# A change to a kernel

A Trainium2 kernel in raw Bass for eight cores. Each change is traced through the code before it is run; then its result is given, and at the end why.

## The inputs

From the reference program:

~~~python
D_MODEL = 1024
BATCH = 8
SEQ = 2048
DEPTH = 1
GRID_W = 64
CTX_LEN = 256
LRU_WIDTH = 1024
LRU_HEADS = 8
LRU_HEAD_DIM = LRU_WIDTH // LRU_HEADS
LRU_C = 8.0
CONV_WIDTH = 4
CONV_PAD_LEFT = 2
CONV_PAD_RIGHT = CONV_WIDTH - 1 - CONV_PAD_LEFT
FOURIER_WIDTH = 512
FOURIER_GROUPS = 4
FOURIER_GROUP_DIM = FOURIER_WIDTH // FOURIER_GROUPS
N_BRANCHES = 2
IN_COLS = 2 * LRU_WIDTH + FOURIER_WIDTH + N_BRANCHES * D_MODEL
D_FF = 4 * D_MODEL
N_MOD = 6
EPS = 1e-6
POS_MAX_PERIOD = 10000.0
def setup_inputs(seed: int = 0) -> dict:
    key = jax.random.key(seed)
    ks = jax.random.split(key, 24)
    f32 = jnp.float32
    nrm = lambda k, shape, fan_in: jax.random.normal(k, shape, f32) * (fan_in ** -0.5)
    u = jax.random.uniform(ks[12], (DEPTH, 2, LRU_WIDTH), f32, minval=0.9, maxval=0.999)
    s = u ** (1.0 / LRU_C)
    lam = jnp.log(s) - jnp.log1p(-s)
    return {
        "x": jax.random.normal(ks[0], (BATCH, SEQ, D_MODEL), f32),
        "c": jax.random.normal(ks[1], (BATCH, D_MODEL), f32),
        "ctx": jax.random.normal(ks[2], (BATCH, CTX_LEN, D_MODEL), f32),
        "c_ctx": jax.random.normal(ks[3], (D_MODEL,), f32),
        "w_mod": nrm(ks[4], (DEPTH, D_MODEL, N_MOD * D_MODEL), D_MODEL),
        "b_mod": 0.01 * jax.random.normal(ks[5], (DEPTH, N_MOD * D_MODEL), f32),
        "g_mix": 1.0 + 0.05 * jax.random.normal(ks[6], (DEPTH, D_MODEL), f32),
        "w_in": nrm(ks[7], (DEPTH, D_MODEL, IN_COLS), D_MODEL),
        "conv_w": nrm(ks[8], (DEPTH, CONV_WIDTH, LRU_WIDTH), CONV_WIDTH),
        "conv_b": 0.01 * jax.random.normal(ks[9], (DEPTH, LRU_WIDTH), f32),
        "w_a": nrm(ks[10], (DEPTH, 2, LRU_HEADS, LRU_HEAD_DIM, LRU_HEAD_DIM), LRU_HEAD_DIM),
        "b_a": 0.01 * jax.random.normal(ks[11], (DEPTH, 2, LRU_WIDTH), f32),
        "w_x": nrm(ks[13], (DEPTH, 2, LRU_HEADS, LRU_HEAD_DIM, LRU_HEAD_DIM), LRU_HEAD_DIM),
        "b_x": 0.01 * jax.random.normal(ks[14], (DEPTH, 2, LRU_WIDTH), f32),
        "lam": lam,
        "w_lru_out": nrm(ks[15], (DEPTH, LRU_WIDTH, D_MODEL), LRU_WIDTH),
        "w_f_out": nrm(ks[16], (DEPTH, FOURIER_WIDTH, D_MODEL), FOURIER_WIDTH),
        "w_out": nrm(ks[17], (DEPTH, D_MODEL, D_MODEL), D_MODEL),
        "g_mlp": 1.0 + 0.05 * jax.random.normal(ks[18], (DEPTH, D_MODEL), f32),
        "w1": nrm(ks[19], (DEPTH, D_MODEL, D_FF), D_MODEL),
        "w2": nrm(ks[20], (DEPTH, D_FF, D_MODEL), D_FF),
        "g_final": 1.0 + 0.05 * jax.random.normal(ks[21], (D_MODEL,), f32),
    }
~~~

## The kernel

This version passes the check below. Parts that the changes do not touch are left out, as marked.

~~~python
import math
import numpy as np
import ml_dtypes
from contextlib import ExitStack
import concourse.bass as bass
import concourse.mybir as mybir
from concourse.bass_utils import run_bass_kernel_spmd
F32 = mybir.dt.float32
BF16 = mybir.dt.bfloat16
AF = mybir.ActivationFunctionType
ALU = mybir.AluOpType
T = 2048
D = 1024
CT = 256
TL = CT + T
XL = TL + CT
EPS = 1e-6
NV = 176
GMOD1, GMOD1C, GMOD2, HGT1 = 0, 8, 16, 24
HBA, HBX, HCS, NQ, QQ, EPSC = 32, 48, 64, 80, 81, 82
V_C, V_CC, V_BM, V_GMIX, V_GMLP, V_CW, V_CB, V_BA, V_BX, V_LAM, V_GF = 0, 8, 16, 64, 72, 80, 112, 120, 136, 152, 168
XOFF = [0] + [CT + b * 512 for b in range(4)]
BLEN = [CT, 512, 512, 512, 512]
DOFF = [XOFF, [T] + [b * 512 for b in range(4)]]
BO = (2, 3, 0, 1)
SUMS = (0, 4, 8, 10, 12, 16)
# ... lines 27 to 35 stand in the diff
W1B = (0, 1, 4, 5)
W2B = (2, 3, 6)
FORD = tuple(range(8)) + tuple(range(16, 32)) + tuple(range(8, 16))
KB = 1024
def build_program():
    nc = bass.Bass("TRN2", target_bir_lowering=False)
    def din(name, shape, dt=F32):
        return nc.dram_tensor(name, shape, dt, kind="ExternalInput").ap()
    x_d = din("x", [4, 128, 8, 512])
    ctx_d = din("ctx", [128, 8, CT])
    pos_d = din("pos", [128, 384])
    vecs_d = din("vecs", [128, NV])
    wma_d = din("wma", [4, 128, 8, 512])
    wmb_d = din("wmb", [16, 128, 2, 8, 128])
    win_d = din("win", [20, 128, 8, 128])
    wg1_d = din("wg1", [4, 128, 2, 8, 128])
    wg2_d = din("wg2", [8, 128, 8, 128])
    wg_d = din("wg", [8, 128, 4, 128])
    wlru_d = din("wlru", [4, 128, 2, 8, 128])
    wfo_d = din("wfo", [8, 128, 4, 128])
    wout_d = din("wout", [2, 128, 4, 8, 128])
    w1_d = din("w1", [8, 128, 4, 8, 128])
    w2_d = din("w2", [8, 128, 32, 128])
    fc_d = din("fc", [128, 256], BF16)
    ct_d = din("ctab", [2, 128, 4, 512], BF16)
    st_d = din("stab", [2, 128, 4, 512], BF16)
    alt_d = din("alt", [128, 2], BF16)
    midrow_d = din("midrow", [1, 512], BF16)
    identf_d = din("identf", [128, 128], F32)
    out_d = nc.dram_tensor("out", [4, 128, 8, 512], F32, kind="ExternalOutput").ap()
    x1_d = nc.dram_tensor("x1_scr", [4, 128, 8, 512], F32, kind="Internal").ap()
    banks = [nc.alloc_psum_tensor("bank%d" % i, [128, 512], F32) for i in range(8)]
# ... lines 68 to 84 left out
    vecs = keep("vecs", [128, NV], F32)
# ... lines 86 to 138 left out
    for d in range(2):
        thr.append(at("thr%d" % d, [128, TL], F32, o))
        aa.append(at("aa%d" % d, [128, TL], F32, o + 4 * TL))
        o += 8 * TL
    mult = [at("mult%d" % d, [128, TL], BF16, o + d * 2 * TL) for d in range(2)]
    o += 4 * TL
    thi = [at("thi%d" % d, [128, TL], BF16, o + d * 2 * TL) for d in range(2)]
    o += 4 * TL
    xc1 = at("xc1", [128, XL], BF16, o)
    o += 2 * XL
    xc = [xc0, xc1]
# ... lines 150 to 208 left out
    pe_u, a_mir, v_fold, v_quad, v_umid = sem("pe_u"), sem("a_mir"), sem("v_fold"), sem("v_quad"), sem("v_umid")
    pe_z, a_z, v_z, pe_zm, a_zm = sem("pe_z"), sem("a_z"), sem("v_z"), sem("pe_zm"), sem("a_zm")
    pe_p, pe_q, pe_ny, a_p, a_ny, v_yf = sem("pe_p"), sem("pe_q"), sem("pe_ny"), sem("a_p"), sem("a_ny"), sem("v_yf")
    pe_f, v_f, p_dg = sem("pe_f"), sem("v_f"), sem("p_dg")
    pe_g, a_g, a_exp, a_sqg, a_mult = (
        sem("pe_g"), sem("a_g"), sem("a_exp"), sem("a_sqg"), sem("a_mult"))
    v_t1, v_bt, v_h, v_hs, v_yl = sem("v_t1"), sem("v_bt"), sem("v_h"), sem("v_hs"), sem("v_yl")
    pe_g2, a_g2, pe_fo, v_t2 = sem("pe_g2"), sem("a_g2"), sem("pe_fo"), sem("v_t2")
    pe_uy, a_uy, pe_mm, v_mm = sem("pe_uy"), sem("a_uy"), sem("pe_mm"), sem("v_mm")
    v_hv2 = sem("v_hv2")
    pe_g1, a_g1, pe_l, v_tm, v_mg = sem("pe_g1"), sem("a_g1"), sem("pe_l"), sem("v_tm"), sem("v_mg")
    p_xp, pe_o, v_x1, a_sq2, v_acc2 = sem("p_xp"), sem("pe_o"), sem("v_x1"), sem("a_sq2"), sem("v_acc2")
    pe_s2, a_rt2, a_rs2, v_xn2, a_h2 = sem("pe_s2"), sem("a_rt2"), sem("a_rs2"), sem("v_xn2"), sem("a_h2")
    pe_1, a_1, v_1 = sem("pe_1"), sem("a_1"), sem("v_1")
    pe_2, v_2, a_sq3, v_acc3 = sem("pe_2"), sem("v_2"), sem("a_sq3"), sem("v_acc3")
    pe_s3, a_rt3, a_rs3, v_fin = sem("pe_s3"), sem("a_rt3"), sem("a_rs3"), sem("v_fin")
    ring, place = [], {}
    def piece(kind, i, s, n):
        place[kind, i] = len(ring)
        ring.append((s, n))
    def piece4(kind, i, bs=range(4)):
        s = {"fo": v_t2, "g2": a_g2, "uy": a_uy}[kind]
        for b in bs:
            piece(kind, 4 * i + b, s, 4 * i + b + 1)
    def mods_before(h, j):
        return sum(sum(m) for m in MODS[:h]) + sum(MODS[h][:j])
    def piece_mod(h, j):
        if MODS[h][j]:
            piece("mod", mods_before(h, j), v_mm, mods_before(h, j) + 1)
    piece4("g2", 0)
    piece4("fo", 0)
    piece_mod(0, 2)
    for h in range(1, 8):
        piece4("uy", h - 1)
        if h == 7:
            piece4("uy", 7)
        piece_mod(h, 0)
        if h == 6:
            piece4("fo", 5)
        piece4("g2", h, range(2 if h == 7 else 0, 4))
        piece_mod(h, 1)
        if h != 5:
            piece4("fo", h)
        piece_mod(h, 2)
        if h == 6:
            piece4("g2", 7, range(2))
    assert mods_before(7, 2) == 16
    def g1_at(b, dc):
        return 8 * (dc // 4) + 4 * b + dc % 4 if b < 2 else 8 * b + dc
    def g1_bank(i):
        return banks[G1B[i % 6] if i < 16 else 4 + i % 2]
    def yv(h):
        return yt[:, :, h, :]
    def sp_prog(e):
        e.dma_start(out=vecs[:], in_=vecs_d).then_inc(d_vec, 16)
        e.dma_start(out=pos[:], in_=pos_d).then_inc(d_pos, 16)
        e.dma_start(out=identf[:], in_=identf_d).then_inc(d_id, 16)
        def load_x(n):
            for i in range(2):
                e.dma_start(out=xb[n][:, 4 * i:4 * i + 4, :], in_=x_d[BO[n]][:, 4 * i:4 * i + 4, :]).then_inc(d_x[n][i], 16)
        load_x(0)
        load_x(1)
        e.wait_ge(d_wf[1], 16)
        load_x(2)
        load_x(3)
        e.dma_start(out=xcb[:], in_=ctx_d).then_inc(d_ctx, 16)
        e.dma_start(out=fcm[:], in_=fc_d).then_inc(d_four, 16)
        e.dma_start(out=alt[:], in_=alt_d).then_inc(d_four, 16)
        e.dma_start(out=midrow[:], in_=midrow_d).then_inc(d_four, 16)
        e.wait_ge(a_h, AH1[3])
# ... lines 279 to 327 left out
    def pe_prog(e):
        def norm_sum(n, parts):
# ... lines 330 to 333 left out
            for q in parts:
                if 2 <= n < 4:
                    e.wait_ge(v_red, 2 * (n - 2) + q // 2 + 1)
                elif n == 4:
# ... lines 338 to 343 left out
        def in_four(n):
            for g in range(4):
# ... lines 346 to 349 left out
                elif n < 3:
                    e.wait_ge(a_mir, 4 * (n - 1) + g + 1)
                else:
                    e.wait_ge(v_fold, 2 * (g + 1))
                for k in range(8):
                    if g == 0 and n == 0:
                        e.wait_ge(v_hm, k + 1)
                    elif g == 0 and n >= 2 and k >= 6:
                        e.wait_ge(v_hm, 2 * n + k - 1)
                    elif g == 0:
# ... lines 360 to 366 left out
        def in_x(h, b):
# ... lines 368 to 370 left out
            if i >= 2:
                e.wait_ge(v_f, i - 1)
# ... lines 373 to 378 left out
            ins.then_inc(pe_f, 1)
        def conv(h, b):
# ... lines 381 to 384 left out
            e.wait_ge(v_f, max(10 * h + 5, i - 1))
            n = BLEN[b]
# ... lines 387 to 389 left out
            ins.then_inc(pe_f, 1)
        def chan_dft(n):
            g, j = n // 4, n % 4
            e.wait_ge(v_quad, 4 * (g + 1))
            if n >= 2:
                e.wait_ge(a_z if j % 2 == 0 else v_z, n // 2)
            bank = banks[6 + j % 2]
            for i in range(2):
                ts = slice((2 * j + i) * 128, (2 * j + i + 1) * 128)
                e.matmul(bank[:, i * 256:i * 256 + 128], lhsT=ue[g][:, ts], rhs=fcm[:, 0:128], start=True, stop=True)
                ins = e.matmul(bank[:, i * 256 + 128:i * 256 + 256], lhsT=uo[g][:, ts], rhs=fcm[:, 128:256],
                               start=True, stop=True)
            ins.then_inc(pe_z, 1)
        def seq_dft(n):
            g, par = n // 2, n % 2
            e.wait_ge(a_p, n) if n > 0 else e.wait_ge(a_z, 8)
            if n == 0:
                e.wait_ge(v_z, 8)
                e.wait_ge(d_tab[0], 16)
                e.wait_ge(d_tab[1], 16)
            for i in range(4):
                ins = e.matmul(banks[6][:], lhsT=Z[:, 4 * par + i, g, 0:128], rhs=ctab[:, par, i, :], start=i == 0,
                               stop=par == 1 and i == 3)
            if par == 0:
                e.wait_ge(a_zm, 1)
                ins = e.matmul(banks[6][:], lhsT=zmid[0:1, g * 128:(g + 1) * 128], rhs=midrow[0:1, :], start=False, stop=True)
            ins.then_inc(pe_p, 1)
            if n > 0:
                e.wait_ge(v_yf, 2 * n)
            for i in range(4):
                ins = e.matmul(banks[7][:], lhsT=Z[:, 4 * par + i, g, 128:256], rhs=stab[:, par, i, :], start=i == 0,
                               stop=i == 3)
            ins.then_inc(pe_q, 1)
        def seq_middle():
            e.wait_ge(a_p, 8)
            for g in range(4):
                for i in range(4):
                    e.matmul(banks[6][:, g:g + 1], lhsT=Z[:, i, g, 0:128], rhs=alt[:, 0:1], start=i == 0, stop=False)
                ins = e.matmul(banks[6][:, g:g + 1], lhsT=zmid[0:1, g * 128:(g + 1) * 128], rhs=midrow[0:1, 0:1],
                               start=False, stop=True)
            ins.then_inc(pe_ny, 1)
        def gates(h, d, b):
            p = 10 * h + 5 * d + b
            n = BLEN[b]
            if d == 0:
                e.wait_ge(v_f, 10 * h + 5 + b + 1)
                if b == 0:
                    e.wait_ge(d_wgt, 16 * (h + 1))
            for q in range(2):
                if p >= 2:
                    e.wait_ge(a_g, 2 * (p - 2) + q + 1)
                e.matmul(banks[2 * (p % 2) + q][:, 0:n], lhsT=wgt[:, 2 * q + d, :], rhs=xc[h % 2][:, XOFF[b]:XOFF[b] + n],
# ... lines 442 to 448 left out
        def gate2(dc, b):
            if b == 0:
                e.wait_ge(d_wg2, 16 * (dc + 1))
            bank = bank_for("g2", 4 * dc + b)
            for k in range(8):
                ins = e.matmul(bank[:], lhsT=wg2[:, k, :], rhs=hT[:, b, k, :], start=k == 0, stop=k == 7)
            ins.then_inc(pe_g2, 1)
        def four_out(dc, b):
            if b == 0:
                e.wait_ge(d_wfo, 16 * (dc + 1))
            bank = bank_for("fo", 4 * dc + b)
            for k in range(4):
                ins = e.matmul(bank[:], lhsT=wfo[:, k, :], rhs=yfT[:, k, b * 512:(b + 1) * 512], start=k == 0, stop=k == 3)
            ins.then_inc(pe_fo, 1)
        def in_y(h, b):
# ... lines 464 to 468 left out
            bank = bank_for("uy", 4 * h + b)
            for k in range(8):
                ins = e.matmul(bank[:], lhsT=w[:, k, :], rhs=hT[:, b, k, :], start=k == 0, stop=k == 7)
            ins.then_inc(pe_uy, 1)
        def mod_rest(h, j):
            if MODS[h][j] == 0:
                return
            i = mods_before(h, j)
            e.wait_ge(d_wmb, 16 * (i + 1))
            bank = bank_for("mod", i)
            for c in range(2):
                for k in range(8):
                    ins = e.matmul(bank[:, c:c + 1], lhsT=wmb[:, c, k, :], rhs=siluc[:, k:k + 1], start=k == 0, stop=k == 7)
            ins.then_inc(pe_mm, 1)
        def gate1(b, dcs):
            for dc in dcs:
                i = g1_at(b, dc)
                if b == 0 and dc % 2 == 0:
                    e.wait_ge(d_wg1[dc // 2], 16)
                if i >= 16:
                    e.wait_ge(a_g1, i - 1)
                elif i >= 6:
                    e.wait_ge(a_g1, i - 5)
                elif i == 2:
                    e.wait_ge(a_g, 160)
                elif i == 0:
                    e.wait_ge(v_f, 80)
                for k in range(8):
                    ins = e.matmul(g1_bank(i)[:], lhsT=wg1[dc // 4][:, dc % 4, k, :], rhs=hT[:, b, k, :], start=k == 0,
                                   stop=k == 7)
                ins.then_inc(pe_g1, 1)
# ... lines 500 to 534 left out
        def up(b, f):
# ... lines 536 to 541 left out
            elif i == 0:
# ... lines 543 to 549 left out
        def down(p, j):
# ... lines 551 to 556 left out
            elif i == 0:
# ... lines 558 to 565 left out
        def sum3(p):
            cs = PART[p]
            if p == 0:
                e.wait_ge(a_rt2, 4)
            else:
                e.wait_ge(a_rt3, p)
            e.wait_ge(v_acc3, 7 * (p + 1))
            e.matmul(banks[7][:, 0:cs.stop - cs.start], lhsT=ones[:], rhs=acc3[:, cs], start=True, stop=True).then_inc(pe_s3, 1)
        e.wait_ge(v_ones, 1)
        norm_sum(0, range(4))
        norm_sum(1, range(4))
        e.wait_ge(a_pre, 1)
        for b in range(4):
            e.wait_ge(d_wma[b], 16)
            for j in range(4):
                for k in range(8):
                    ins = e.matmul(banks[b][:, 2 * j:2 * j + 2], lhsT=wma[b][:, k, j * 128:(j + 1) * 128],
                                   rhs=siluc[:, k:16:8], start=k == 0, stop=k == 7)
            ins.then_inc(pe_mod, 1)
        in_four(0)
        in_x(0, 0)
        in_four(1)
        norm_sum(2, (2,))
        in_x(0, 1)
        in_four(2)
        in_x(0, 2)
        norm_sum(4, range(4))
        in_four(3)
        in_x(0, 3)
        in_x(0, 4)
        e.wait_ge(d_four, 48)
# ... lines 597 to 604 stand in the diff
                if h == 0:
                    in_x(1, b)
                    for n in ZX[b]:
                        chan_dft(n)
                elif b < 4:
                    in_y(h - 1, b)
            mod_rest(h, 0)
            if h == 0:
                e.wait_ge(v_umid, 4)
                e.wait_ge(v_z, 8)
                for q in range(4):
                    ins = e.matmul(banks[7][0:1, q * 128:(q + 1) * 128], lhsT=umid[:, q:q + 1], rhs=fcm[:, 0:128],
                                   start=True, stop=True)
                ins.then_inc(pe_zm, 1)
                for b in range(5):
                    conv(1, b)
                    if b % 2 == 1:
                        seq_dft(b // 2)
            elif h < 6:
                for b in range(5):
                    conv(h + 1, b)
            elif h == 6:
                for b in range(4):
                    four_out(5, b)
            for b in range(5):
                gates(h, 1, b)
                if b < 4:
                    if h == 0:
                        seq_dft(2 + b)
                    elif h < 7:
                        gate2(h, b)
                    else:
                        in_y(7, b)
            mod_rest(h, 1)
# ... lines 639 to 655 stand in the diff
                gate2(7, 3)
                gate1(0, (2, 3))
            if h != 5:
                for b in range(4):
                    four_out(h, b)
            mod_rest(h, 2)
            if h == 6:
                gate2(7, 0)
                gate2(7, 1)
        gate1(1, range(4))
        gate1(0, range(4, 8))
        gate1(1, range(4, 8))
        lru_out(0)
# ... lines 669 to 677 stand in the diff
        for b in range(4):
            for f in range(32):
                up(b, f)
                if f == 3:
                    if b == 0:
                        sum2(3)
                    else:
                        sum3(b - 1)
            for j in range(8):
                down(b, j)
        for j in range(8):
            down(4, j)
            if j == 1:
                sum3(3)
        sum3(4)
    def act_prog(e):
        def squares(n, q):
            src = xcb if n == 4 else xb[n]
            w = CT if n == 4 else 512
            if n == 4:
                e.wait_ge(d_ctx, 16)
            else:
                e.wait_ge(v_add, 2 * n + q // 2 + 1)
            if n == 4 and q >= 2:
                e.wait_ge(p_tree, q - 1)
            elif 4 * n + q >= 2:
                e.wait_ge(v_tree, 4 * n + q - 1)
            e.activation(out=sq[q % 2][:, :, 0:w], in_=src[:, 2 * q:2 * q + 2, :], func=AF.Square).then_inc(a_sq, 1)
        def root(n):
            w = CT if n == 4 else 512
            e.wait_ge(pe_sum, SUMS[n + 1])
            if n >= 2:
                e.wait_ge(v_xn, 5 * (n - 1))
            e.activation(out=rs[n % 2][:, 0:w], in_=banks[6 + n % 2][:, 0:w], func=AF.Ln, scale=1.0 / D,
                         bias=hv[:, EPSC:EPSC + 1]).then_inc(a_rt, 1)
            e.wait_ge(a_rt, n + 1)
            e.activation(out=rs[n % 2][:, 0:w], in_=rs[n % 2][:, 0:w], func=AF.Exp, scale=-0.5).then_inc(a_rs, 1)
        def modulate(n, ks):
            if n == 1:
                e.wait_ge(v_hv, 2)
            for k in ks:
                e.wait_ge(v_xn, 5 * n + XNK[k] + 1)
                if n == 4:
                    e.activation(out=hcT[:, k, :], in_=xcb[:, k, :], func=AF.Identity,
                                 scale=hv[:, GMOD1C + k:GMOD1C + k + 1], bias=modC[:, k:k + 1]).then_inc(a_h, 1)
                else:
                    e.activation(out=hT[:, BO[n], k, :], in_=xb[n][:, k, :], func=AF.Identity,
                                 scale=hv[:, GMOD1 + k:GMOD1 + k + 1], bias=modL[:, k:k + 1]).then_inc(a_h, 1)
        def mirror(n, g):
            i = 4 * n + g
            e.wait_ge(pe_u, i + 1)
            if n == 0:
                e.activation(out=mir[g][:, 1024:1025], in_=banks[i % 4][:, 0:1], func=AF.Identity)
            e.activation(out=mir[g][:, n * 512:(n + 1) * 512], in_=banks[i % 4][:], func=AF.Identity).then_inc(a_mir, 1)
        def x_out(b):
            e.wait_ge(pe_f, b + 1)
            if b == 0:
# ... lines 735 to 740 stand in the diff
            e.activation(out=Z[:, 2 * j:2 * j + 2, g, :], in_=banks[6][:].rearrange("p (a b) -> p a b", a=2),
                         func=AF.Identity).then_inc(a_z, 1)
        def gates(h, d, b):
            col = d * 8 + h
            if h > 0 and b == 0:
                e.wait_ge(v_bt, 2 * (h - 1) + d + 1)
            n = BLEN[b]
            do = DOFF[d][b]
            p = 10 * h + 5 * d + b
            e.wait_ge(pe_g, 2 * p + 1)
            e.activation(out=thr[d][:, do:do + n], in_=banks[2 * (p % 2)][:, 0:n], func=AF.Tanh, scale=0.5,
                         bias=hv[:, HBA + col:HBA + col + 1]).then_inc(a_g, 1)
            e.wait_ge(pe_g, 2 * p + 2)
            e.activation(out=thi[d][:, do:do + n], in_=banks[2 * (p % 2) + 1][:, 0:n], func=AF.Tanh, scale=0.5,
                         bias=hv[:, HBX + col:HBX + col + 1]).then_inc(a_g, 1)
        def decay(h, d):
            col = d * 8 + h
            if h > 0:
                e.wait_ge(v_h, 2 * (h - 1) + d + 1)
            e.wait_ge(a_g, 20 * h + 10 * d + 10)
            e.activation(out=aa[d][:], in_=thr[d][:], func=AF.Exp, scale=hv[:, HCS + col:HCS + col + 1],
                         bias=hv[:, HCS + col:HCS + col + 1]).then_inc(a_exp, 1)
        def square(h, d):
            e.wait_ge(a_exp, 2 * h + d + 1)
            e.activation(out=thr[d][:], in_=aa[d][:], func=AF.Square).then_inc(a_sqg, 1)
        def root_gate(h, d):
            e.wait_ge(a_sqg, 2 * h + d + 1)
            if h > 0:
                if d == 0:
                    e.wait_ge(v_hs, h)
                else:
                    e.wait_ge(v_yl, h)
            e.activation(out=mult[d][:], in_=thr[d][:], func=AF.Sqrt, scale=hv[:, NQ:NQ + 1],
                         bias=hv[:, QQ:QQ + 1]).then_inc(a_mult, 1)
        def gate2(dc, b):
            i = 4 * dc + b
            if dc > 0:
                e.wait_ge(v_t2, i - 3)
            e.wait_ge(pe_g2, i + 1)
            e.activation(out=g2b[:, b, :], in_=banks[6 + place["g2", i] % 2][:], func=AF.Tanh, scale=0.5).then_inc(a_g2, 1)
# ... lines 781 to 785 left out
        def gate1(b, dcs):
            for dc in dcs:
                i = g1_at(b, dc)
                if b >= 2:
                    e.wait_ge(v_tm, 8 * (b - 2) + dc + 1)
                elif b == 1 and dc == 0:
                    e.wait_ge(a_mult, 16)
                e.wait_ge(pe_g1, i + 1)
                e.activation(out=g1[b % 2][:, G1S[dc], :], in_=g1_bank(i)[:], func=AF.Tanh, scale=0.5).then_inc(a_g1, 1)
# ... lines 795 to 806 left out
        def norm2(b):
# ... lines 808 to 810 left out
            e.activation(out=rs2[:], in_=banks[6 + b % 2][:], func=AF.Ln, scale=1.0 / D,
                         bias=hv[:, EPSC:EPSC + 1]).then_inc(a_rt2, 1)
# ... lines 813 to 815 left out
        def modulate2(b, k):
            e.wait_ge(v_xn2, 8 * b + k + 1)
            e.activation(out=hT[:, b, k, :], in_=xn2[k % 2][:], func=AF.Identity, scale=hv[:, GMOD2 + k:GMOD2 + k + 1],
                         bias=modL[:, 24 + k:25 + k]).then_inc(a_h2, 1)
# ... lines 820 to 838 left out
        def root3(p):
            cs = PART[p]
            e.wait_ge(pe_s3, p + 1)
            e.activation(out=sq3[:, cs], in_=banks[7][:, 0:cs.stop - cs.start], func=AF.Ln, scale=1.0 / D,
                         bias=hv[:, EPSC:EPSC + 1]).then_inc(a_rt3, 1)
# ... lines 844 to 846 left out
        e.activation(out=siluc[:], in_=vecs[:, 0:16], func=AF.Silu).then_inc(a_pre, 1)
        e.activation(out=hv[:, HCS:HCS + 16], in_=vecs[:, V_LAM:V_LAM + 16], func=AF.Exp, scale=-1.0).then_inc(a_pre, 1)
        e.wait_ge(a_pre, 2)
        e.activation(out=hv[:, HCS:HCS + 16], in_=hv[:, HCS:HCS + 16], func=AF.Ln, bias=1.0).then_inc(a_pre, 1)
        e.wait_ge(v_pre, 1)
        for q in range(4):
            squares(0, q)
        root(0)
        for q in range(4):
            squares(1, q)
        root(1)
        modulate(1, range(8))
        for g in range(4):
            mirror(0, g)
        squares(2, 0)
        squares(2, 1)
        x_out(0)
        squares(2, 2)
        squares(2, 3)
        for g in range(4):
            mirror(1, g)
        root(2)
        squares(3, 0)
        squares(3, 1)
        modulate(2, range(6))
        squares(3, 2)
        squares(3, 3)
        x_out(1)
        for q in range(4):
            squares(4, q)
        root(3)
        modulate(3, range(6))
        root(4)
        x_out(2)
# ... lines 881 to 888 stand in the diff
            e.wait_ge(pe_p, n + 1)
            e.activation(out=psb[n % 2][:], in_=banks[6][:], func=AF.Identity).then_inc(a_p, 1)
        for h in range(8):
            for b in range(5):
# ... lines 893 to 900 stand in the diff
            if h < 7:
                decay(h, 0)
                if h == 0:
                    p_out(0)
                square(h, 0)
            if h == 0:
                p_out(1)
            for b in range(5):
                gates(h, 1, b)
                if b < 4 and h == 0:
                    p_out(2 + b)
                elif b < 4 and h < 7:
                    gate2(h, b)
                elif b < 4:
                    gelu(7, b)
            if h == 7:
                decay(7, 0)
                gate1(0, (0, 1))
                square(7, 0)
            decay(h, 1)
            if h == 0:
                p_out(6)
            if h == 7:
                gate2(7, 2)
                gate2(7, 3)
            square(h, 1)
            if h == 0:
                p_out(7)
                e.wait_ge(pe_ny, 1)
                e.activation(out=yfT[:, :, 1024:1025], in_=banks[6][:, 0:4].rearrange("p (a b) -> p a b", b=1),
                             func=AF.Identity).then_inc(a_ny, 1)
            if h == 7:
                gate1(0, (2, 3))
            root_gate(h, 0)
            root_gate(h, 1)
            if h == 6:
                gate2(7, 0)
                gate2(7, 1)
            if h == 0:
                e.wait_ge(v_yf, 16)
                for b in range(4):
                    gate2(0, b)
        gate1(1, range(4))
        gate1(0, range(4, 8))
        gate1(1, range(4, 8))
        gate1(2, range(8))
        for b in range(3):
            squares2(b)
            norm2(b)
            for k in range(8):
                modulate2(b, k)
# ... lines 952 to 958 stand in the diff
                relu(b, f)
                if b == 0 and f == 5:
                    norm2(3)
                if b == 0 and 6 <= f < 14:
                    modulate2(3, f - 6)
                if b > 0 and f == 5:
                    root3(b - 1)
            for j in range(8):
                square3(b, j)
        for j in range(8):
            square3(4, j)
            if j == 1:
                root3(3)
        root3(4)
    def rev(t):
        return bass.AP(t, TL - 1, [[TL, 128], [-1, TL]])
    def vec_prog(e):
        def add_pos(n, i):
            b = BO[n]
            e.wait_ge(d_pos, 16)
            e.wait_ge(d_x[n][i], 16)
            rows = bass.AP(pos, 8 * b, [[384, 128], [32, 4], [1, 8], [0, 64]])
            cols = bass.AP(pos, 128, [[384, 128], [64, 4], [0, 8], [1, 64]])
            v = xb[n][:, 4 * i:4 * i + 4, :].rearrange("p k (r c) -> p k r c", r=8)
            e.tensor_tensor(out=v, in0=v, in1=rows if i == 0 else cols, op=ALU.add).then_inc(v_add, 1)
        def tree(n, q):
            e.wait_ge(a_sq, 4 * n + q + 1)
            if n > 0 and q == 0:
                e.wait_ge(pe_sum, SUMS[n])
            e.tensor_tensor(out=red[q][:], in0=sq[q % 2][:, 0, :], in1=sq[q % 2][:, 1, :],
# ... lines 989 to 1012 left out
        def fold(n, g):
            b = BO[n]
            i = 4 * n + g
            bank = banks[i % 4]
# ... lines 1017 to 1021 left out
            first, mirrored = bank[:, 0:1], m[:, at0:at0 + 1]
# ... lines 1023 to 1029 left out
            e.tensor_tensor(out=(eh if b else el)[g][:], in0=bank[:], in1=back, op=ALU.add).then_inc(v_fold, 1)
            e.tensor_tensor(out=(oh if b else ol)[g][:], in0=bank[:], in1=back, op=ALU.subtract).then_inc(v_fold, 1)
        def quad(g):
            e.wait_ge(v_fold, 8 + 2 * (g + 1))
            cos_high = bass.AP(eh[g], 511, [[512, 128], [-1, 511]])
            sin_high = bass.AP(oh[g], 511, [[512, 128], [-1, 511]])
            e.tensor_tensor(out=ue[g][:, 1:512], in0=el[g][:, 1:512], in1=cos_high, op=ALU.add).then_inc(v_quad, 1)
            e.tensor_tensor(out=ue[g][:, 513:1024], in0=el[g][:, 1:512], in1=cos_high, op=ALU.subtract).then_inc(v_quad, 1)
            e.tensor_tensor(out=uo[g][:, 1:512], in0=ol[g][:, 1:512], in1=sin_high, op=ALU.subtract).then_inc(v_quad, 1)
            e.tensor_tensor(out=uo[g][:, 513:1024], in0=ol[g][:, 1:512], in1=sin_high, op=ALU.add).then_inc(v_quad, 1)
        def x_out(h, b):
            i = 10 * h + b
            e.wait_ge(pe_f, i + 1)
            dst = uxcp[:, 2:2 + CT] if b == 4 else uxp[:, 2 + BO[b] * 512:2 + (BO[b] + 1) * 512]
            e.tensor_copy(out=dst, in_=banks[4 + i % 2][:, 0:CT if b == 4 else 512]).then_inc(v_f, 1)
        def conv_out(h, b):
            i = 10 * h + 5 + b
            n = BLEN[b]
            cb = vecs[:, V_CB + h:V_CB + h + 1]
            bank = banks[4 + i % 2]
            e.wait_ge(pe_f, i + 1)
            ins = e.tensor_scalar(out=xc[h % 2][:, XOFF[b]:XOFF[b] + n], in0=bank[:, 0:n], scalar1=cb, scalar2=None,
                                  op0=ALU.add)
            if b == 0:
                ins = e.tensor_scalar(out=xc[h % 2][:, TL:TL + n], in0=bank[:, 0:n], scalar1=cb, scalar2=None, op0=ALU.add)
            ins.then_inc(v_f, 1)
        def z_out(n):
            g, j = n // 4, n % 4
            e.wait_ge(pe_z, n + 1)
            e.tensor_copy(out=Z[:, 2 * j:2 * j + 2, g, :],
                          in_=banks[7][:].rearrange("p (a b) -> p a b", a=2)).then_inc(v_z, 1)
        def y_four(n):
# ... lines 1062 to 1066 left out
            e.tensor_tensor(out=yfT[:, g, par:1024:2], in0=psb[n % 2][:], in1=banks[7][:], op=ALU.add).then_inc(v_yf, 1)
            j0 = 1 - par
            back = bass.AP(yfT, g * T + T - par - 2 * j0, [[4 * T, 128], [-2, 512 - j0]])
            e.tensor_tensor(out=back, in0=psb[n % 2][:, j0:512], in1=banks[7][:, j0:512], op=ALU.subtract).then_inc(v_yf, 1)
        def gate_x(h, d):
            e.wait_ge(a_g, 20 * h + 10 * d + 10)
            e.wait_ge(v_f, 10 * h + 10)
            e.scalar_tensor_tensor(out=thi[d][:], in0=thi[d][:], scalar=1.0,
                                   in1=xc[h % 2][:, 0:TL] if d == 0 else xc[h % 2][:, CT:XL],
# ... lines 1076 to 1090 left out
        def both(h):
            e.wait_ge(v_h, 2 * h + 2)
            e.tensor_tensor(out=mult[1][:, 0:T], in0=mult[0][:, CT:TL], in1=mult[1][:, 0:T], op=ALU.add).then_inc(v_hs, 1)
# ... lines 1094 to 1104 left out
        def mod_rest(h, j):
            if MODS[h][j] == 0:
                return
            i = mods_before(h, j)
            c0 = 16 + 2 * i
            e.wait_ge(pe_mm, i + 1)
            e.tensor_tensor(out=modL[:, c0:c0 + 2], in0=banks[6 + place["mod", i] % 2][:, 0:2],
                            in1=vecs[:, V_BM + c0:V_BM + c0 + 2], op=ALU.add).then_inc(v_mm, 1)
# ... lines 1113 to 1172 left out
        def final(p, js):
            cs = PART[p]
            e.wait_ge(a_rs3, p + 1)
            for j in js:
                xx = x2a[min(p, 3)] if j < 4 else x2b
                e.scalar_tensor_tensor(out=xx[:, j % 4, cs], in0=xx[:, j % 4, cs], scalar=vecs[:, V_GF + j:V_GF + j + 1],
# ... lines 1179 to 1184 left out
        e.tensor_scalar(out=hv[:, HBA:HBA + 16], in0=vecs[:, V_BA:V_BA + 16], scalar1=0.5, scalar2=None, op0=ALU.mult)
        e.tensor_scalar(out=hv[:, HBX:HBX + 16], in0=vecs[:, V_BX:V_BX + 16], scalar1=0.5, scalar2=None, op0=ALU.mult)
# ... lines 1187 to 1193 left out
        normalise(0)
        reduce(1)
        normalise(1)
        for b in range(4):
            vb = V_BM + 4 * b
            e.wait_ge(pe_mod, b + 1)
            e.tensor_tensor(out=modL[:, 4 * b:4 * b + 4], in0=banks[b][:, 0:8:2], in1=vecs[:, vb:vb + 4], op=ALU.add)
            e.tensor_tensor(out=modC[:, 4 * b:4 * b + 4], in0=banks[b][:, 1:8:2], in1=vecs[:, vb:vb + 4],
                            op=ALU.add).then_inc(v_mod, 1)
        e.wait_ge(v_mod, 4)
        e.scalar_tensor_tensor(out=hv[:, GMOD1:GMOD1 + 8], in0=modL[:, 8:16], scalar=1.0, in1=vecs[:, V_GMIX:V_GMIX + 8],
                               op0=ALU.add, op1=ALU.mult).then_inc(v_hv, 1)
        e.scalar_tensor_tensor(out=hv[:, GMOD1C:GMOD1C + 8], in0=modC[:, 8:16], scalar=1.0,
                               in1=vecs[:, V_GMIX:V_GMIX + 8], op0=ALU.add, op1=ALU.mult).then_inc(v_hv, 1)
        modulate(0, range(8))
        add_pos(2, 0)
        add_pos(2, 1)
        reduce(2)
        add_pos(3, 0)
        add_pos(3, 1)
        normalise(2)
        modulate(2, (6, 7))
        reduce(3)
        fold(2, 0)
        fold(2, 1)
        normalise(3)
        modulate(3, (6, 7))
        fold(2, 2)
        fold(2, 3)
        normalise(4)
# ... lines 1224 to 1241 stand in the diff
        for h in range(8):
            if h > 1:
                scan(h - 1, 0)
            mod_rest(h, 0)
            if h < 6:
                for b in range(5):
                    conv_out(h + 1, b)
                    if h == 0 and b % 2 == 1:
                        y_four(b // 2)
            if h == 6:
                for b in range(4):
                    four_out(5, b)
            if h > 0:
                scan(h - 1, 1)
                both(h - 1)
                y_lru(h - 1)
            gate_x(h, 0)
            if h == 0:
                for n in range(2, 6):
                    y_four(n)
            mod_rest(h, 1)
            for b in range(2):
                if h < 6:
                    x_out(h + 2, b)
                if h == 6:
                    conv_out(7, b)
            if h == 0:
                y_four(6)
            gate_x(h, 1)
# ... lines 1271 to 1277 stand in the diff
            if h == 0:
                scale_x(0, 0)
                scale_x(0, 1)
                scan(0, 0)
            if h != 5:
                for b in range(4):
                    four_out(h, b)
            mod_rest(h, 2)
            if h > 0:
                scale_x(h, 0)
                if h == 7:
                    scan(7, 0)
                scale_x(h, 1)
        scan(7, 1)
        both(7)
        y_lru(7)
        e.wait_ge(v_mm, 16)
        e.scalar_tensor_tensor(out=hv[:, GMOD2:GMOD2 + 8], in0=modL[:, 32:40], scalar=1.0, in1=vecs[:, V_GMLP:V_GMLP + 8],
                               op0=ALU.add, op1=ALU.mult)
        e.tensor_scalar(out=hv[:, HGT1:HGT1 + 8], in0=modL[:, 16:24], scalar1=0.5, scalar2=None,
                        op0=ALU.mult).then_inc(v_hv2, 1)
        e.wait_ge(v_hv2, 1)
        for b in range(4):
            merge(b)
            if b > 0:
                for k in range(5, 8):
                    normalise2(b - 1, k)
            residual(b)
        for b in range(4):
            for f in range(32):
# ... lines 1308 to 1319 left out
    def pool_prog(e):
# ... lines 1321 to 1332 left out
        def load_x(h):
            if h > 0:
                e.wait_ge(pe_f, 10 * (h - 1) + 5)
# ... lines 1336 to 1352 left out
        def diag(h):
# ... lines 1354 to 1356 left out
            else:
                e.wait_ge(pe_f, 10 * h)
            for k in range(4):
                e.tensor_scalar(out=dg[:, k, :], in0=identf[:], scalar1=vecs[:, V_CW + k * 8 + h:V_CW + k * 8 + h + 1],
# ... lines 1361 to 1383 left out
        diag(1)
        load_x(2)
        for h in range(8):
            if h == 7:
                e.wait_ge(pe_f, 80)
                e.dma_start(out=wg1[0][:, 0:2, :, :], in_=wg1_d[0]).then_inc(d_wg1[0], 16)
                e.wait_ge(v_t1, 14)
                e.dma_start(out=wg1[0][:, 2:4, :, :], in_=wg1_d[1]).then_inc(d_wg1[1], 16)
            elif h > 0:
                load_y(h)
                if MODS[h][0]:
                    load_mod(mods_before(h, 1))
            if h < 6:
                diag(h + 2)
            if h == 6:
                load_fo(6)
            if h < 7:
                load_gates(h + 1)
            if 0 < h < 7:
                load_g2(h + 1)
            if MODS[h][1]:
                load_mod(mods_before(h, 2))
            if h < 5:
                load_x(h + 3)
            if h == 5:
                e.wait_ge(pe_f, 75)
                e.dma_start(out=wx[:], in_=win_d[15]).then_inc(d_wx, 16)
            if h == 0:
                e.wait_ge(pe_ny, 1)
                load_y(0)
# ... lines 1414 to 1420 stand in the diff
            e.dma_start(out=wg1[1][:, 2 * i:2 * i + 2, :, :], in_=wg1_d[2 + i]).then_inc(d_wg1[2 + i], 16)
        e.wait_ge(v_t2, 32)
        e.wait_ge(pe_uy, 32)
        for i in range(4):
            e.dma_start(out=wlru[i // 2][:, 2 * (i % 2):2 * (i % 2) + 2, :, :], in_=wlru_d[i]).then_inc(d_wlru[i], 16)
        e.wait_ge(v_h, 15)
        e.wait_ge(a_mult, 16)
        for i in range(2):
            e.dma_start(out=wout[:, 4 * i:4 * i + 4, :, :], in_=wout_d[i]).then_inc(d_wout[i], 16)
        e.wait_ge(d_pos2, 16)
        def load_up(b):
            for i in range(2):
                e.dma_start(out=w1[:, 8 * b + 4 * i:8 * b + 4 * i + 4, :, :], in_=w1_d[2 * b + i]).then_inc(d_w1[2 * b + i], 16)
        for b in range(4):
            e.wait_ge(d_xp[b], 32)
            add_pos(xp[b], b)
            if b == 3:
                e.wait_ge(d_x1s[1], 32)
                e.wait_ge(v_xn2, 16)
                load_up(0)
                e.wait_ge(v_mg, 24)
                load_up(2)
        e.wait_ge(v_mg, 32)
        load_up(3)
        for j in range(8):
            if j == 2:
                e.wait_ge(pe_o, 32)
                e.wait_ge(v_xn2, 32)
                e.wait_ge(d_x1s[2], 32)
                e.wait_ge(d_x1s[3], 32)
                load_up(1)
# ... lines 1452 to 1502 left out
def kernel(x, c, ctx, c_ctx, w_mod, b_mod, g_mix, w_in, conv_w, conv_b, w_a, b_a, w_x, b_x,
# ... lines 1504 to 1535 left out
    for b in range(B):
# ... lines 1537 to 1539 left out
        m["vecs"] = np.ascontiguousarray(np.concatenate([_fm(c[b])] + common_cols, axis=1))
        assert m["vecs"].shape == (128, NV)
# ... lines 1542 to 1549 left out
~~~

## The check

Each version is built for the chip and then run in the instruction-level simulator with its race detector on. The run must end, and the outputs must be finite and agree with the reference within bounds. A version can fail by a data race, a semaphore race, a deadlock, NaN or inf, wrong values, a read of memory that it has not written, or a refusal by the build. The simulator fills memory that was never written with NaN and refuses most reads of bytes that still belong to an earlier tile.

## Change 1, to the kernel above

~~~diff
--- before.py
+++ after.py
@@ -27,9 +27,8 @@
 AH1 = (0, 0, 8, 14, 20)
 XN = (0, 1, 2, 4, 6, 8)
 XNK = (0, 1, 2, 2, 3, 3, 4, 4)
-ZC = ((0,), (1,), (2, 3), (4, 5), (6, 7))
-ZX = ((8, 9), (10, 11), (12, 13), (14, 15), ())
-MODS = ((0, 0, 1), (1, 1, 1), (1, 1, 1), (1, 1, 1), (1, 1, 1), (1, 1, 1), (0, 0, 0), (0, 0, 0))
+ZX = ((0, 1, 2), (3, 4, 5), (6, 7, 8, 9), (10, 11, 12), (13, 14, 15))
+MODS = ((0, 0, 1), (1, 1, 1), (1, 1, 0), (1, 1, 0), (1, 1, 0), (1, 1, 0), (1, 1, 1), (1, 0, 0))
 G1S = (4, 5, 6, 7, 0, 1, 2, 3)
 G1B = (4, 5, 0, 1, 2, 3)
 PART = (slice(0, 512), slice(0, 512), slice(0, 512), slice(0, 256), slice(256, 512))
@@ -597,8 +596,6 @@
         e.wait_ge(a_rt, 5)
         for b in range(5):
             conv(0, b)
-            for n in ZC[b]:
-                chan_dft(n)
         for h in range(8):
             for b in range(5):
                 gates(h, 0, b)
@@ -639,17 +636,20 @@
             if h < 6:
                 for b in range(5):
                     in_x(h + 2, b)
-                    if h == 0 and b % 2 == 1:
-                        seq_dft(6 + b // 2)
+                    if h == 0 and 1 <= b < 3:
+                        seq_dft(5 + b)
+                    if h == 0 and b == 2:
+                        seq_middle()
+                        e.wait_ge(a_ny, 1)
+                        e.wait_ge(v_yf, 16)
+                        gate2(0, 0)
+                        gate2(0, 1)
             if h == 6:
                 for b in range(5):
                     conv(7, b)
             if h == 0:
-                seq_middle()
-                e.wait_ge(a_ny, 1)
-                e.wait_ge(v_yf, 16)
-                for b in range(4):
-                    gate2(0, b)
+                gate2(0, 2)
+                gate2(0, 3)
             if h == 7:
                 gate1(0, (0, 1))
                 gate2(7, 2)
@@ -669,9 +669,10 @@
         gate1(2, range(8))
         out_proj(0)
         lru_out(1)
-        gate1(3, range(8))
+        gate1(3, range(4))
         out_proj(1)
         lru_out(2)
+        gate1(3, range(4, 8))
         out_proj(2)
         lru_out(3)
         out_proj(3)
@@ -735,6 +736,16 @@
                 e.wait_ge(p_zero, 4)
             dst = uxcp[:, 2:2 + CT] if b == 4 else uxp[:, 2 + BO[b] * 512:2 + (BO[b] + 1) * 512]
             e.activation(out=dst, in_=banks[4 + b % 2][:, 0:CT if b == 4 else 512], func=AF.Identity).then_inc(v_f, 1)
+        def conv_out(h, b):
+            i = 10 * h + 5 + b
+            n = BLEN[b]
+            cb = vecs[:, V_CB + h:V_CB + h + 1]
+            bank = banks[4 + i % 2]
+            e.wait_ge(pe_f, i + 1)
+            ins = e.activation(out=xc[h % 2][:, XOFF[b]:XOFF[b] + n], in_=bank[:, 0:n], func=AF.Identity, bias=cb)
+            if b == 0:
+                ins = e.activation(out=xc[h % 2][:, TL:TL + n], in_=bank[:, 0:n], func=AF.Identity, bias=cb)
+            ins.then_inc(v_f, 1)
         def z_out(n):
             g, j = n // 4, n % 4
             e.wait_ge(pe_z, n + 1)
@@ -881,8 +892,8 @@
         modulate(4, range(8))
         x_out(3)
         x_out(4)
-        for n in range(0, 8, 2):
-            z_out(n)
+        for b in range(5):
+            conv_out(0, b)
         def p_out(n):
             if n >= 2:
                 e.wait_ge(v_yf, 2 * (n - 1))
@@ -893,8 +904,10 @@
                 gates(h, 0, b)
                 if h > 0 and b < 4:
                     gelu(h - 1, b)
-                elif b < 4:
-                    z_out(ZX[b][0])
+                elif h == 0:
+                    for n in ZX[b]:
+                        if n % 2 == 0:
+                            z_out(n)
             if h == 0:
                 e.wait_ge(pe_zm, 1)
                 e.activation(out=zmid[:], in_=banks[7][0:1, :], func=AF.Identity).then_inc(a_zm, 1)
@@ -952,7 +965,9 @@
                 if b == 0 and k >= 5:
                     gate1(3, (k - 5,))
             if b == 0:
-                gate1(3, range(3, 8))
+                gate1(3, (3,))
+            if b == 1:
+                gate1(3, range(4, 8))
         squares2(3)
         for b in range(4):
             for f in range(32):
@@ -1224,18 +1239,13 @@
         for g in range(4):
             fold(3, g)
         quad(0)
+        quad(1)
         for b in range(5):
-            conv_out(0, b)
-            if b == 1:
-                quad(1)
-            for n in ZC[b]:
-                if n % 2 == 1:
-                    z_out(n)
-        quad(2)
-        for b in range(5):
+            if b == 0:
+                e.wait_ge(v_f, 10)
             x_out(1, b)
-            if b == 1:
-                quad(3)
+            if b < 2:
+                quad(2 + b)
             for n in ZX[b]:
                 if n % 2 == 1:
                     z_out(n)
@@ -1271,7 +1281,7 @@
             for b in range(2, 5):
                 if h < 6:
                     x_out(h + 2, b)
-                if h == 0 and b == 3:
+                if h == 0 and b == 2:
                     y_four(7)
                 if h == 6:
                     conv_out(7, b)
@@ -1414,7 +1424,7 @@
                 load_g2(1)
             if h < 7 and h != 5:
                 load_fo(h + 1)
-            if MODS[h][2] and mods_before(h + 1, 0) < 16:
+            if MODS[h][2]:
                 load_mod(mods_before(h + 1, 0))
         e.wait_ge(pe_fo, 32)
         for i in range(2):
~~~

### Trace

1. The hunks, in order.
   - Constants: `ZC` goes; `ZX` now carries all of 0..15; `MODS` spreads its 16 pieces up to h=7.
   - PE start: the `chan_dft` calls between the `conv(0, b)` blocks go.
   - PE h=0: `seq_dft(6)` and `seq_dft(7)` at b=1 and 2, then `seq_middle` and `gate2(0, 0)`, `gate2(0, 1)` inside the `in_x(2, b)` loop (banks 6, 7).
   - PE tail: `gate1(3)` splits around `out_proj(1)` and `lru_out(2)`.
   - ACT: new `conv_out`, run for h=0 (banks 4, 5, `xc[0]`, `v_f`); `z_out` takes the even entries of `ZX`; `gate1(3)` splits.
   - DVE: `conv_out(0)` goes; `quad(1..3)` and the odd `z_out` calls move; `wait_ge(v_f, 10)` is new; `y_four(7)` at b=2.
   - Pool: the `< 16` guard on `load_mod` goes.

2. `MODS`. The sum is 1+3+2·4+3+1 = 16, and `mods_before(7, 2)` is 15+1 = 16, so the assert holds. Loads after the initial one: h=0 gives 1; h=1 gives 2, 3, 4; h=2..5 give 5..12 in pairs; h=6 gives 13, 14 and `mods_before(7, 0)` = 15. At h=7 the `elif` branch is skipped and `MODS[7][1]`, `MODS[7][2]` are 0, so no index 16 is asked for. Removing the guard is harmless. The ring is built from the same `MODS` in PE order: g2 0..3, fo 0..3, mod 0, and so on. Where `wmb` lies relative to `wg1[0]` is left out.

3. h=0 second half. Could PE stall for ever inside the `in_x(2, b)` loop? `in_x(2, 2)` has i=22 and needs `v_f` 21, from `x_out(2, 0)`. `seq_dft(7)` needs `a_p` 7 and `v_yf` 14, from `y_four(6)`, which DVE runs after `x_out(2, 1)`. `v_yf` 16 needs `y_four(7)`, now right after `x_out(2, 2)` (`pe_f` 23, already issued). `a_ny` needs only `pe_ny` and ACT's earlier work. `gate2(0, 2)` needs ACT's `gate2(0, 0)`, which follows `a_ny` and `v_yf` 16. Pool's `load_x(3)` waits for `pe_f` 25, after `gate2(0, 0)`; a deadlock would need the first `wg2` load behind it. The h=0 body shows only `load_g2(1)` there, so load 0 precedes the loop. The cycle does not exist.

4. Banks there. `gate2(0, 0)` writes bank 6 after `a_ny` 1, and `gate2(0, 1)` writes bank 7 after `v_yf` 16, so both earlier readers have finished.

5. The `ZX` hand-over. b=0 issues 0, 1, 2: `chan_dft(2)` waits `a_z` 1, which ACT gives in `z_out(0)`. b=1 issues 3, 4, 5: `chan_dft(3)` needs `v_z` 1 (`z_out(1)` after `x_out(1, 0)` and `quad(2)`), `chan_dft(5)` needs `v_z` 2. b=2 issues 6..9: 8 and 9 need `v_quad` 12, from `quad(2)`. b=4 ends with 13, 14, 15: `a_z` and `v_z` both reach 8. Even n read bank 6, odd n bank 7, as `6 + j % 2` says. The chain advances at every trip.

6. `conv_out` on ACT: is the shared `v_f` a semaphore race? ACT makes 1..5 with `x_out` and 6..10 with `conv_out`. DVE's first increment is `x_out(1, 0)`, behind the new `e.wait_ge(v_f, 10)`. The counts 1..10 and 11 up have one source each at any moment. Operands: fp32 PSUM in, bf16 SBUF out, a [128,1] fp32 bias; legal for ScalarE.

7. What did the old producer of `v_f` 6..10 carry with it? On DVE, `conv_out(0, 0)` came after `fold(3, 0..3)` and `quad(0)`. So `v_f` 6 also meant that `fold(3)` was finished. `fold(3, g)` has i=12+g and reads `banks[i % 4]`, banks 0..3: `in0=bank[:]` twice for each g.

8. Who writes banks 0..3 next? `gates(0, 0, 0)` has p=0 and writes `banks[2 * (p % 2) + q]`, banks 0 and 1. Its waits are `v_f` 10·0+5+0+1 = 6 and `d_wgt` 16; `if p >= 2` does not apply. `gates(0, 0, 1)` writes banks 2 and 3 after `v_f` 7. Now `v_f` 6 comes from ACT's `conv_out(0, 0)`, which waits only for `pe_f` 6.

9. Does another edge put `fold(3)` before those matmuls? `in_four(3)` waits `v_fold` 2(g+1), at most 8, which is `fold(2)` only; `fold(3)` makes 9..16. `conv(0, b)` waits `v_f` max(5, i-1), at most 8, all from ACT now. `a_rt` 5 is ACT's `root(4)`. ACT's `modulate(4)` waits on `v_xn` from `normalise(4)`, which DVE runs before `fold(3)`. The removed `chan_dft(0)` between the convs carried `v_quad` 4, and `quad(0)` follows `fold(3)`; its first use is now after `gates(0, 0, 0)` and `in_x(1, 0)`. So both edges that covered banks 0..3 went away together.

10. Remaining ways to order it. `d_wgt` or the conv's unseen lines might carry a wait on `v_fold` through Pool; the deciding lines for `load_gates(0)` and `diag(0)` are left out. Nothing printed on PE, ACT or DVE closes it. The Trainium skill's PSUM page says that a TensorE write and a VectorE read on one bank and quadrant must be kept apart by semaphore, because the hardware does not arbitrate. In time, the `fold(3)` operations run beside `in_x(0, 4)` and five convs, so the reads may often come first, but no ordering says so.

11. Related exposure: ACT's writes of `xc[0]` and `thr[0]` also no longer follow `fold(3)`. Their overlap with fold's buffers is in left-out layout lines, so it adds nothing certain.

12. `gate1(3)` tail. `gate1(3, 4)` is i=28 and needs `a_g1` 27, met by dc 0..2 on ACT. i=30 needs `a_g1` 29, so ACT must pass `norm2(1)` and `modulate2(1)`; DVE feeds those around `merge(2)`, which uses `lru_out(2)`, issued earlier on PE. Where `sum2(1)` is issued is left out. Pool's `load_up(0)` waits `v_xn2` 16, which does not order it after `gate1(3, 4..7)` reading `wg1[1]`; whether `w1` overlaps it is left out.

13. Weighing. The semaphore counts and the loops hold. The earliest fault is the PE write to banks 0 and 1 in `gates(0, 0, 0)` against DVE's reads in `fold(3, 0)` and `fold(3, 1)`: no printed wait orders the two after `conv_out(0)` moved to ACT and `chan_dft(0)` moved behind the gates. The forecast is a data race on PSUM banks, with some doubt for the unseen Pool waits.

Verdict before the run: it fails with a data race (chance of passing: 23 in 100).

### Result

The version failed with a data race.

~~~text
PsumBankConflict: PSUM bank conflict (core 0): PE WRITE(bank0) and the earlier DVE READ(bank0) both use PSUM bank 0, partitions 0-31, and nothing orders them: the earlier instruction is DVE instruction #106 and engine PE is only synchronized with DVE instructions through #102.
Prior Instruction I-8100 : DVE TensorTensor out=[dt.float32@oh0_96_set:[[512, 128], [1, 512]]] in=[dt.float32@bank0_set:[[512, 128], [1, 512]], dt.float32@mir0_71_set+512:[[1032, 128], [-1, 512]]] op=AluOpType.subtract  update:S[v_fold]++1
Current Instruction I-720 :  PE Matmult out=[dt.float32@bank0_set:[[512, 128], [1, 256]]] in=[dt.bfloat16@xc0_102_set:[[2560, 128], [1, 256]], dt.bfloat16@wgt_127_set:[[512, 128], [1, 128]]] start_tensor_calc=True stop_tensor_calc=True tile_size=(128, 128) tile_position=(0, 0)  update:S[pe_g]++1
~~~

## Trying a fix

Steps 7 to 9 found this fault: PE's write to `bank0` in I-720 is `gates(0, 0, 0)`, and DVE #106 is `fold(3, 0)`'s subtract into `oh0`. PE knows DVE only through #102. Waiting for `v_quad` 8 before ACT's `conv_out(0)` restores the order. Two printed places need the same care: `mod_rest(7, 0)` precedes `in_y(7, b)`, but `ring` lists it after them; `load_up(0)` lost cover over `gate1(3)`.

~~~diff
--- before.py
+++ after.py
@@ -240,7 +240,7 @@
     for h in range(1, 8):
         piece4("uy", h - 1)
+        piece_mod(h, 0)
         if h == 7:
             piece4("uy", 7)
-        piece_mod(h, 0)
         if h == 6:
             piece4("fo", 5)
@@ -893,4 +893,5 @@
         x_out(3)
         x_out(4)
+        e.wait_ge(v_quad, 8)
         for b in range(5):
             conv_out(0, b)
@@ -1448,4 +1449,5 @@
                 e.wait_ge(d_x1s[1], 32)
                 e.wait_ge(v_xn2, 16)
+                e.wait_ge(pe_g1, 32)
                 load_up(0)
                 e.wait_ge(v_mg, 24)
~~~

`v_quad` 8 follows every `fold(3)` on DVE, and `v_f` 6 carries it to PE. DVE reaches it before its wait for `v_f` 10, so no cycle arises. The ring now matches PE order, so `mod_rest(7, 0)` should not wait for a later `in_y(7, 2)`. The `pe_g1` wait needs no `w1` load. The remaining risk is a buffer overlap in left-out layout lines, chiefly `thr[0]` against operands of the later `chan_dft` calls. Chance of passing: 66 in 100.

The patched version passed the check.

The run confirms that the reported pair is now ordered; the patched version was not run on a chip. The patch cures the fault but orders more than it needs: `v_fold` 16 would cover the folds. ACT's `conv_out(0)` gives up its overlap with the last folds, `quad(0)` and `quad(1)`. No run tested the `ring` and `pe_g1` hunks alone; the latter guesses that `w1` overlaps `wg1[1]`, whose layout is left out.

## Why change 1 failed

Before the change, DVE's queue protected bank 0: its own `conv_out(0, 0)` came after every `fold(3)`, and the `chan_dft` calls between the convs carried `quad` waits to PE as well.

The Trainium skill's PSUM page gives the rule: a TensorE write and a VectorE read in one bank and quadrant need a semaphore, and the hardware does not arbitrate. On a chip an overlap raises an error and spoils data, and an early write replaces values before they are read.

The trace in hindsight. Steps 7 to 9 decided it.

One sentence of step 2 is false: "The ring is built from the same `MODS` in PE order". At h = 7 the ring put the four `uy` 7 pieces before mod 15, while PE runs `mod_rest(7, 0)` before `in_y(7, 0)`. `MODS[7][0]` had been 0, so the order was inert until the change made it 1. The `ring` hunk restores the order. `bank_for` is left out, so whether the old order makes a hang or an unordered use of a bank is not settled, and it was not run. Step 13's "The semaphore counts and the loops hold" rests on that sentence, so it goes further than the printed code shows.

Step 10's doubt about a covering wait through Pool is settled: the message shows that none orders the pair. Steps 11 and 12 rested partly on left-out layout and placement. The patched version adds a wait at each of those places, so its pass does not show whether either exposure was real. It keeps the `gate1(3)` split.

To carry over. When a producer moves to another engine but keeps its semaphore, list what the old engine had finished before each count. For each access on that list, find what still orders it before the next conflicting access, here the PSUM reads before the next matmul into the bank. When a table turns a zero entry on, compare any statically built order with the issue order at that entry.
